# A change to a kernel

A Trainium2 kernel in raw Bass for eight cores. Each change is traced through the code before it is run; then its result is given, and at the end why.

## The inputs

From the reference program:

~~~python
D_MODEL = 1024
BATCH = 8
SEQ = 2048
DEPTH = 4
N_META = 16
EXPAND = 2
D_INNER = EXPAND * D_MODEL
POOL_WINDOWS = (2, 4, 8, 16)
N_POOL_GROUPS = len(POOL_WINDOWS)
POOL_GROUP = D_INNER // N_POOL_GROUPS
GLA_HEADS = 4
GLA_DK_TOTAL = D_INNER // 2
GLA_DK = GLA_DK_TOTAL // GLA_HEADS
GLA_DV = D_INNER // GLA_HEADS
GATE_RANK = 16
GATE_TAU = 16.0
CHUNK = 64
EPS = 1e-6
N_POOL_LAYERS = (DEPTH + 1) // 2
N_GLA_LAYERS = DEPTH // 2
GLA_IN = 2 * GLA_DK_TOTAL + 2 * D_INNER + GATE_RANK
kernel_name = "hybrid_pool_gla_meta_trunk"
def setup_inputs(seed: int = 0) -> dict:
    key = jax.random.key(seed)
    ks = jax.random.split(key, 16)
    f32 = jnp.float32
    nrm = lambda k, shape, s: jax.random.normal(k, shape, f32) * s
    return {
        "x": nrm(ks[0], (BATCH, SEQ, D_MODEL), 1.0),
        "meta": nrm(ks[1], (N_META, D_MODEL), 1.0),
        "final_norm": 1.0 + nrm(ks[2], (D_MODEL,), 0.02),
        "pool_norm": 1.0 + nrm(ks[3], (N_POOL_LAYERS, D_MODEL), 0.02),
        "pool_w_in": nrm(ks[4], (N_POOL_LAYERS, D_MODEL, 2 * D_INNER), D_MODEL ** -0.5),
        "pool_w_grp": nrm(ks[5], (N_POOL_LAYERS, N_POOL_GROUPS, POOL_GROUP, POOL_GROUP), POOL_GROUP ** -0.5),
        "pool_scale": 1.0 + nrm(ks[6], (N_POOL_LAYERS, D_INNER), 0.02),
        "pool_w_out": nrm(ks[7], (N_POOL_LAYERS, D_INNER, D_MODEL), D_INNER ** -0.5),
        "gla_norm": 1.0 + nrm(ks[8], (N_GLA_LAYERS, D_MODEL), 0.02),
        "gla_w_in": nrm(ks[9], (N_GLA_LAYERS, D_MODEL, GLA_IN), D_MODEL ** -0.5),
        "gla_w_gate2": nrm(ks[10], (N_GLA_LAYERS, GATE_RANK, GLA_DK_TOTAL), GATE_RANK ** -0.5),
        "gla_b_gate": nrm(ks[11], (N_GLA_LAYERS, GLA_DK_TOTAL), 0.1),
        "gla_head_norm": 1.0 + nrm(ks[12], (N_GLA_LAYERS, D_INNER), 0.02),
        "gla_w_out": nrm(ks[13], (N_GLA_LAYERS, D_INNER, D_MODEL), D_INNER ** -0.5),
    }
~~~

## The kernel

This version passes the check below. Parts that the changes do not touch are left out, as marked.

~~~python
from contextlib import ExitStack
import numpy as np
import concourse.bass as bass
import concourse.mybir as mybir
from concourse.bass_utils import run_bass_kernel_spmd
F32 = mybir.dt.float32
BF16 = mybir.dt.bfloat16
AF = mybir.ActivationFunctionType
ALU = mybir.AluOpType
D = 1024
SEQ = 2048
NMETA = 16
L = SEQ + NMETA
# ... lines 14 to 19 left out
BLOCKS = [(0, 144)] + [(144 + 256 * k, 256) for k in range(7)] + [(1936, 128)]
NB = len(BLOCKS)
CHUNKS = [[(0, 16), (16, 128)]] + [[(0, 128), (128, 128)]] * 7 + [[(0, 128)]]
# ... lines 23 to 29 left out
    def up(self, key, by=1):
        self.n += by
        assert key not in self.val and (self.seen is None or self.seen[key] == self.n)
        self.val[key] = self.n
        return self.sem, by
    def at(self, key):
        return self.sem, (1 if self.seen is None else self.seen[key])
# ... lines 37 to 108 left out
def program(nc, seen):
# ... lines 110 to 121 left out
    sb = lambda name, shape, dtype: E(nc.sbuf_tensor(name, shape, dtype))
    hS = sb("h", [128, 8 * L], F32)
    hB = hS[:, 0:8 * 144].rearrange("p (k n) -> p k n", k=8)
    hR = [hS[:, 8 * 144 + 1024 * i:8 * 144 + 1024 * i + 1024] for i in range(15)]
# ... lines 126 to 181 left out
    x_in = [signal("x_in%d" % b) for b in range(NB)]
# ... lines 183 to 201 left out
    hn_in = [signal("hn_in%d" % c) for c in range(2)]
# ... lines 203 to 208 left out
    def hn_ready(h, li, b):
        if b == 0:
            h.wait_ge(*hn_done.at((li, 0, 7)))
        else:
            for c in range(len(CHUNKS[b])):
                h.wait_ge(*hn_in[c].at((li, b)))
# ... lines 215 to 263 left out
    def pe(h):
# ... lines 265 to 270 left out
        def z(t, halves=(0, 1)):
            li, g, b = T[t]
            ui, s = 4 * li + g, g % 2
            c0, n = BLOCKS[b]
            pool = li % 2 == 0
            if by_token(t):
                Wz = Wt[s][2][:, :].rearrange("p (kc n) -> p kc n", kc=8)
                for c, (o, m) in enumerate(CHUNKS[b]):
                    if g == 0:
                        hn_ready(h, li, b)
                    bank(c, (sz_gated, (t, c)))
                    for kc in range(8):
                        ins = h.matmul(PS[c][:, :], lhsT=hnT[:, kc, c0 + o:c0 + o + m], rhs=Wz[:, kc, :], start=kc == 0, stop=kc == 7)
                    ins.then_inc(*z_full.up((t, c)))
                return
            for k in halves:
                if b == 0:
                    for q in ((2 * k, 2 * k + 1) if pool else range(4)):
                        h.wait_ge(*w_in[s][1 if pool else 2][q].at((ui, "z")))
                if g == 0:
                    hn_ready(h, li, b)
                bank(k, (y_gated, (t, k)) if pool else (sz_gated, (t, k)))
                pz = iview(k, n)
                for f in range(2):
                    for kc in range(8):
                        w = (Wt[s][1][:, :].rearrange("p (k kc n) -> p k kc n", k=2, kc=8)[:, k, kc, f * 128:(f + 1) * 128] if pool else
                             Wt[s][2][:, :].rearrange("p (kc n) -> p kc n", kc=8)[:, kc, (2 * k + f) * 128:(2 * k + f + 1) * 128])
                        ins = h.matmul(pz[:, f, :], lhsT=w, rhs=hnT[:, kc, c0:c0 + n], start=kc == 0, stop=kc == 7)
                ins.then_inc(*z_full.up((t, k)))
        def u(t):
            li, g, b = T[t]
            ui, s = 4 * li + g, g % 2
            c0, n = BLOCKS[b]
            Wc = Wt[s][0][:, :].rearrange("p (kc n) -> p kc n", kc=8)
            for k in range(2):
# ... lines 306 to 311 left out
                for f in range(2):
                    for kc in range(8):
                        ins = h.matmul(pu[:, f, :], lhsT=Wc[:, kc, (2 * k + f) * 128:(2 * k + f + 1) * 128], rhs=hnT[:, kc, c0:c0 + n],
                                       start=kc == 0, stop=kc == 7)
                ins.then_inc(*u_full.up((t, k)))
        def outp(t, now):
            li, g, b = T[t]
            ui, s = 4 * li + g, g % 2
            n, lo = BLOCKS[b][1], lo_of(t)
            w = n - lo
            Wo = Wt[s][2 if li % 2 == 0 else 3][:, :].rearrange("p (oc n) -> p oc n", oc=4)
            if b == 0:
                for q in range(4):
                    h.wait_ge(*(w_in[s][2][q].at((ui, "o")) if li % 2 == 0 else wo_scaled.at((ui, q))))
            if by_token(t):
                for landed in outputs_in(t):
                    h.wait_ge(*landed)
            else:
                h.wait_ge(*(f_step.at((t, "y")) if li % 2 == 0 else y_scaled.at(t)))
            for gg in range(pieces(t)):
                p = out_bank(now, gg)
                bank(p, (added, (t, gg)))
                if b > 0:
                    o = CHUNKS[b][gg // 2][0]
                    for kc in range(4):
                        ins = h.matmul(PS[p][:, :], lhsT=Y[t % 3][:, kc, o:o + 128], rhs=Wo[:, kc, 512 * (gg % 2):512 * (gg % 2) + 512], start=kc == 0, stop=kc == 3)
                    ins.then_inc(*out_full.up((t, gg)))
                    continue
                po = PS[p][:, 0:2 * w].rearrange("p (f m) -> p f m", f=2)
                for f in range(2):
                    for kc in range(4):
                        ins = h.matmul(po[:, f, :], lhsT=Wo[:, kc, (2 * gg + f) * 128:(2 * gg + f + 1) * 128], rhs=Y[t % 3][:, kc, lo:n],
                                       start=kc == 0, stop=kc == 3)
                ins.then_inc(*out_full.up((t, gg)))
        def fold(ui, mt, p):
# ... lines 347 to 349 left out
            if mt == 0:
                for q in ((2, 3) if ui == 0 else (0, 1)):
                    h.wait_ge(*w_in[1 if ui == 0 else s][2][q].at((ui, "g")))
            if mt % 4 == 0:
                for q in range(2):
                    h.wait_ge(*w_in[s][3][mt // 2 + q].at((ui, "u")))
            bank(p, (fold_out, (ui, mt)))
            for fc in range(4):
                ins = h.matmul(PS[p][:, :], lhsT=wu(s)[:, mt // 4, fc, (mt % 4) * 128:(mt % 4 + 1) * 128], rhs=wgv[:, fc, :], start=fc == 0, stop=fc == 3)
            ins.then_inc(*fold_full.up((ui, mt)))
# ... lines 360 to 365 left out
        def rank(lb, p):
            c0, n = BLOCKS[lb[1]]
# ... lines 368 to 371 left out
            for e_ in range(2):
                for q in range(4):
                    ins = h.matmul(PS[p][32 * q:32 * q + 32, 0:n], lhsT=Wglr[:, 2 * q + e_, :], rhs=hnT[:, 2 * q + e_, c0:c0 + n], start=e_ == 0, stop=e_ == 1)
            ins.then_inc(*rank_full.up(lb))
        def gates(t):
            li, g, b = T[t]
            c0, n = BLOCKS[b]
# ... lines 379 to 384 left out
            for dc in range(2):
                ins = h.matmul(pg[:, dc, :], lhsT=wg2[:, (g % 2) * 256 + dc * 128:(g % 2) * 256 + (dc + 1) * 128], rhs=glrT[:, c0:c0 + n], start=True, stop=True)
            ins.then_inc(*gate_full.up(t))
        def qk(t, which):
            li, g, b = T[t]
            ui, s = 4 * li + g, g % 2
            c0, n = BLOCKS[b]
# ... lines 392 to 401 left out
            for dc in range(2):
                for kc in range(8):
                    ins = h.matmul(pq[:, dc, :], lhsT=Wm[:, kc, dc * 128:(dc + 1) * 128], rhs=hnT[:, kc, c0:c0 + n], start=kc == 0, stop=kc == 7)
            ins.then_inc(*(k_full if which == "k" else q_full).up(t))
        def v(t, c):
            li, g, b = T[t]
            ui, s = 4 * li + g, g % 2
            c0 = BLOCKS[b][0] + CHUNKS[b][c][0]
            Wv = Wt[s][1][:, :].rearrange("p (kc n) -> p kc n", kc=8)
            if b == 0 and c == 0:
                for q in range(4):
                    h.wait_ge(*w_in[s][1][q].at((ui, "v")))
            p = (2, 4)[c]
            bank(p, (v_out, (t, c)))
            if b == 0 and c == 0:
                for e_ in range(2):
                    for q in range(4):
                        ins = h.matmul(PS[p][32 * q:32 * q + 32, :], lhsT=hnT[:, 2 * q + e_, c0:c0 + 32], rhs=Wv[:, 2 * q + e_, :], start=e_ == 0, stop=e_ == 1)
                ins.then_inc(*v_full.up((t, c)))
                return
            for kc in range(8):
                ins = h.matmul(PS[p][:, :], lhsT=hnT[:, kc, c0:c0 + 128], rhs=Wv[:, kc, :], start=kc == 0, stop=kc == 7)
            ins.then_inc(*v_full.up((t, c)))
        def att(t):
            par = t % 2
            h.wait_ge(*q_done.at(t))
            bank(3, (am_done, (t, todo(t)[-1][0])))
            for c, o, m in todo(t):
                for dc in range(2):
                    ins = h.matmul(PS[3][:, o:o + m], lhsT=keys_of(t, dc, c), rhs=qe[par][:, dc, o:o + m], start=dc == 0, stop=dc == 1)
            ins.then_inc(*att_full.up(t))
        def kv(t, c):
            li, g, b = T[t]
            if FIRST[b] + c == 16:
                return
            gc = gchunk(t, c)
            h.wait_ge(*v_out.at((t, c)))
            for dc in range(2):
                h.wait_ge(*kd_waits(t, c, dc))
                p = KV_BANK[c][dc]
                bank(p, (s_done, (t, c, dc)))
                h.matmul(PS[p][:, :], lhsT=kd[t % 2][:, dc, c, :], rhs=vb[gc % 3][:, :], start=True, stop=True).then_inc(*kv_full.up((t, c, dc)))
        def core(t, c):
            li, g, b = T[t]
            if c not in [i[0] for i in todo(t)]:
                return
            o, m = CHUNKS[b][c]
            par, gc, first = t % 2, gchunk(t, c), FIRST[b] + c == 0
            h.wait_ge(*am_done.at((t, c if b in (0, NB - 1) else 1)))
            h.wait_ge(*v_out.at((t, c)))
            if not first:
                h.wait_ge(*sb_done.at(before(t, c, 1) + (1,)))
            bank(5, (yt_done, (t, c)))
            if by_token(t):
                h.matmul(PS[5][:, :], lhsT=am[par][:, o:o + m], rhs=vb[gc % 3][:, :], start=True, stop=False)
                for dc in range(2):
                    ins = h.matmul(PS[5][:, :], lhsT=qe[par][:, dc, o:o + m], rhs=Sb[(gc + 1) % 2][dc][:, :], start=False, stop=dc == 1)
                ins.then_inc(*core_full.up((t, c)))
                return
            po = PS[5][:, 0:4 * m].rearrange("p (f m) -> p f m", f=4)
            for ec in range(4):
                ins = h.matmul(po[:, ec, :], lhsT=vb[gc % 3][:, ec * 128:(ec + 1) * 128], rhs=am[par][:, o:o + m], start=True, stop=first)
                if not first:
                    for dc in range(2):
                        ins = h.matmul(po[:, ec, :], lhsT=Sb[(gc + 1) % 2][dc][:, ec * 128:(ec + 1) * 128], rhs=qe[par][:, dc, o:o + m], start=False, stop=dc == 1)
            ins.then_inc(*core_full.up((t, c)))
        def rows(t):
            n, lo = BLOCKS[T[t][2]][1], lo_of(t)
            h.wait_ge(*os_step.at((t, len(CHUNKS[T[t][2]]) - 1, 1)))
            bank(5, (rs_step, (t, 0)))
            h.matmul(PS[5][:, lo:n], lhsT=ones[:], rhs=os_[:, lo:n], start=True, stop=True).then_inc(*row_full.up(t))
        h.wait_ge(*consts_set.at("ones"))
        for _ in range(72):
            h.matmul(PS[0][:, 0:128], lhsT=ones[:], rhs=ones[:], start=True, stop=True)
        stat((0, 0))
# ... lines 477 to 487 stand in the diff
            lb, rb = summed(t), ranked(t)
            if is_pool(t):
                if rb:
                    rank(rb, 3)
                if folds(t, 0):
                    fold(*folds(t, 0), 3)
                z(t, (0,))
                z(t, (1,))
                u(t)
                for t0 in OUT_AT.get(t, []):
                    outp(t0, t)
                if folds(t, 1):
                    fold(*folds(t, 1), 2)
                if is_gla(t + 1):
                    qk(t + 1, "k")
                    qk(t + 1, "q")
                if lb:
                    stat(lb)
            elif is_gla(t):
                z(t)
                if normed_late(t - 1):
                    rows(t - 1)
                att(t)
                v(t, 0)
                if len(CHUNKS[T[t][2]]) > 1:
                    v(t, 1)
                kv(t, 0)
                if is_gla(t + 1):
                    qk(t + 1, "k")
                if is_gla(t + 1) and T[t][2] == NB - 1:
                    qk(t + 1, "q")
                if is_gla(t + 2):
                    gates(t + 2)
                core(t, 0)
                for t0 in OUT_AT.get(t, []):
                    outp(t0, t)
                if folds(t, 0):
                    fold(*folds(t, 0), 2)
                if len(CHUNKS[T[t][2]]) > 1:
                    kv(t, 1)
                if is_gla(t + 1) and T[t][2] < NB - 1:
                    qk(t + 1, "q")
                if len(CHUNKS[T[t][2]]) > 1:
                    core(t, 1)
                if folds(t, 1):
                    fold(*folds(t, 1), 4)
                if rb:
                    rank(rb, 6)
                if lb:
                    stat(lb)
            elif t >= NT:
                for t0 in OUT_AT.get(t, []):
                    outp(t0, t)
                if lb:
                    stat(lb)
            if is_gla(t + 2) and not is_gla(t):
                gates(t + 2)
    def scalar(h):
        def sig_a(t, k):
            if k >= parts(t):
                return
            n = 256 if by_token(t) else BLOCKS[T[t][2]][1]
            h.wait_ge(*z_full.at((t, k)))
            if t > 0:
                h.wait_ge(*gate_used(t - 1, k))
# ... lines 553 to 565 left out
        def sig(t, k):
            sig_a(t, k)
            sig_b(t, k)
            sig_c(t, k)
# ... lines 570 to 583 left out
        def fold_evict(ui, mt, p):
            h.wait_ge(*fold_full.at((ui, mt)))
            h.activation(out=Wt[ui % 2][0][:, mt * 512:(mt + 1) * 512], in_=PS[p][:, :], func=AF.Copy).then_inc(*fold_out.up((ui, mt)))
        def squares(lb):
            li, b = lb
            if b > 0:
                for c, tile in tiles_in(b):
                    if li == 0:
                        h.wait_ge(*x_in[b].at(0))
                    else:
                        h.wait_ge(*added.at((TLAST(li, b), 2 * c + 1)))
                    if b == 1:
                        h.wait_ge(*stat_full.at((li, 0)))
                    elif li < 4:
                        h.wait_ge(*hn_free(hn_prev(li, b, c), c))
                    h.activation(out=hn[c][:, :], in_=tile, func=AF.Square, accum_out=nsq[:, c:c + 1]).then_inc(*nsq_done.up(lb + (c,)))
                m = len(CHUNKS[b])
                h.wait_ge(*nsq_done.at(lb + (m - 1,)))
                pb = hn_prev(li, b, 0)
                if pb:
                    h.wait_ge(*hn_row.at(pb + (len(CHUNKS[pb[1]]) - 1,)))
                h.activation(out=nrt[:, 0:m], in_=nsq[:, 0:m], func=AF.Ln, scale=1.0 / D, bias=epsc[:, 0:1]).then_inc(*nrt_step.up(lb + (0,)))
                h.wait_ge(*nrt_step.at(lb + (0,)))
                h.activation(out=nrt[:, 0:m], in_=nrt[:, 0:m], func=AF.Exp, scale=-0.5).then_inc(*nrt_step.up(lb + (1,)))
                return
            n = BLOCKS[0][1]
            hf = hnT[:, :, 0:n].bitcast(F32).rearrange("p (k a) m -> p k a m", a=2)
            if li == 0:
                h.wait_ge(*x_in[0].at(0))
            else:
                h.wait_ge(*added.at((TLAST(li, 0), 3)))
                for c in range(2):
                    h.wait_ge(*hn_free((li - 1, 8 - c), c))
            h.activation(out=sqA[:, :, 0:n], in_=hB[:, 0:4, :], func=AF.Square).then_inc(*sq_done.up(lb + (0,)))
            h.activation(out=hf, in_=hB[:, 4:8, :].rearrange("p k (a m) -> p k a m", a=2), func=AF.Square).then_inc(*sq_done.up(lb + (1,)))
# ... lines 619 to 625 left out
            h.activation(out=r, in_=r, func=AF.Ln, scale=1.0 / D, bias=epsc[:, 0:1]).then_inc(*rstd_step.up(lb + (0,)))
            h.wait_ge(*rstd_step.at(lb + (0,)))
            h.activation(out=r, in_=r, func=AF.Exp, scale=-0.5).then_inc(*rstd_step.up(lb + (1,)))
        def rank_evict(lb, p):
            c0, n = BLOCKS[lb[1]]
            h.wait_ge(*rank_full.at(lb))
            h.activation(out=glrT[:, c0:c0 + n], in_=PS[p][:, 0:n], func=AF.Copy).then_inc(*rank_out.up(lb))
        def gates1(t):
            li, g, b = T[t]
            n = BLOCKS[b][1]
            pg = iview(2, n)
            h.wait_ge(*gate_full.at(t))
            if t == 9 * 4:
                h.wait_ge(*nbias_set.at(0))
            if is_gla(t - 1):
                h.wait_ge(*scan_done.at(t - 1))
            for dc in range(2):
                i = li // 2 * 8 + g * 2 + dc
                h.activation(out=la[:, dc, 0:n], in_=pg[:, dc, :], func=AF.Exp, scale=-1.0, bias=nbias[:, i:i + 1]).then_inc(*gate_exp.up((t, dc)))
            h.wait_ge(*gate_exp.at((t, 1)))
            h.activation(out=la[:, :, 0:n], in_=la[:, :, 0:n], func=AF.Ln, bias=1.0).then_inc(*gate_ln.up(t))
        def gates2(t):
            n = BLOCKS[T[t][2]][1]
            h.wait_ge(*scan_done.at(t))
            if is_gla(t - 1):
                h.wait_ge(*k_done.at(t - 1))
            h.activation(out=Ek[:, :, 0:n], in_=Eq[:, :, 0:n], func=AF.Exp, scale=1.0 / 16).then_inc(*ek_done.up(t))
            h.activation(out=Eq[:, :, 0:n], in_=Eq[:, :, 0:n], func=AF.Exp, scale=-1.0 / 16).then_inc(*eq_done.up(t))
        def v_evict(t, c):
            h.wait_ge(*v_full.at((t, c)))
            if T[t][1:] == (0, 0) and c == 0:
                h.wait_ge(*f_step.at((t - 1, "y")))
            if before(t, c, 3):
                h.wait_ge(*core_full.at(core_near(t, c, 3)))
            h.activation(out=vb[gchunk(t, c) % 3][:, :], in_=PS[(2, 4)[c]][:, :], func=AF.Copy).then_inc(*v_out.up((t, c)))
        def square_out(t, c):
            if c not in [i[0] for i in todo(t)]:
                return
            m = CHUNKS[T[t][2]][c][1]
            h.wait_ge(*core_full.at((t, c)))
            if by_token(t):
                if normed_late(t - 1):
                    h.wait_ge(*y_scaled.at(t - 1))
                elif parts(t - 1) > c:
                    h.wait_ge(*y_in[(t - 1) % 2][c].at(t - 1))
                h.activation(out=yT[c][:, :], in_=PS[5][:, :], func=AF.Square, accum_out=ssq[:, c:c + 1]).then_inc(*o2_done.up((t, c)))
                h.wait_ge(*o2_done.at((t, c)))
                if parts(t - 1) > c and by_token(t - 1):
                    h.wait_ge(*yt_done.at((t - 1, c)))
                h.activation(out=rt[:, c:c + 1], in_=ssq[:, c:c + 1], func=AF.Ln, scale=1.0 / 512, bias=epsc[:, 0:1]).then_inc(*rt_step.up((t, c, 0)))
                h.wait_ge(*rt_step.at((t, c, 0)))
                h.activation(out=rt[:, c:c + 1], in_=rt[:, c:c + 1], func=AF.Exp, scale=-0.5).then_inc(*rt_step.up((t, c, 1)))
                return
            po = PS[5][:, 0:4 * m].rearrange("p (f m) -> p f m", f=4)
            if o2_prev(t, c):
                h.wait_ge(*os_step.at(o2_prev(t, c) + (0,)))
            h.activation(out=o2[:, :, 0:m], in_=po, func=AF.Square).then_inc(*o2_done.up((t, c)))
        def row_a(t):
            n, lo = BLOCKS[T[t][2]][1], lo_of(t)
            h.wait_ge(*row_full.at(t))
            h.activation(out=rs[:, lo:n], in_=PS[5][:, lo:n], func=AF.Ln, scale=1.0 / 512, bias=epsc[:, 0:1]).then_inc(*rs_step.up((t, 0)))
        def row_b(t):
            n, lo = BLOCKS[T[t][2]][1], lo_of(t)
            h.wait_ge(*rs_step.at((t, 0)))
            h.activation(out=rs[:, lo:n], in_=rs[:, lo:n], func=AF.Exp, scale=-0.5).then_inc(*rs_step.up((t, 1)))
        squares((0, 0))
# ... lines 692 to 709 stand in the diff
        u_evict(2, 0)
        u_evict(2, 1)
        sig(2, 0)
        sig(2, 1)
        squares((0, 4))
        for t in range(OPEN, NT + FLUSH):
            sq, lb, nb, rb = squared(t), summed(t), scaled(t), ranked(t)
            if nb:
                rstd(nb)
            if is_gla(t + 1) and not is_gla(t - 1):
                gates1(t + 1)
            if is_pool(t):
                if rb:
                    rank_evict(rb, 3)
                if folds(t, 0):
                    fold_evict(*folds(t, 0), 3)
                sig(t, 0)
                sig(t, 1)
                if lb:
                    high(lb)
                if is_gla(t + 1):
                    gates2(t + 1)
                u_evict(t, 0)
                u_evict(t, 1)
                if folds(t, 1):
                    fold_evict(*folds(t, 1), 2)
                if sq:
                    squares(sq)
            elif is_gla(t):
                sig(t, 0)
                sig_a(t, 1)
                if normed_late(t - 1):
                    row_a(t - 1)
                sig_b(t, 1)
                if normed_late(t - 1):
                    row_b(t - 1)
                sig_c(t, 1)
                v_evict(t, 0)
                if len(CHUNKS[T[t][2]]) > 1:
                    v_evict(t, 1)
                if is_gla(t + 1):
                    gates2(t + 1)
                if lb:
                    high(lb)
                if is_gla(t + 2):
                    gates1(t + 2)
                square_out(t, 0)
                if sq:
                    squares(sq)
                if folds(t, 0):
                    fold_evict(*folds(t, 0), 2)
                if len(CHUNKS[T[t][2]]) > 1:
                    square_out(t, 1)
                if folds(t, 1):
                    fold_evict(*folds(t, 1), 4)
                if rb:
                    rank_evict(rb, 6)
            elif t >= NT:
                if lb:
                    high(lb)
                if sq:
                    squares(sq)
    def vector(h):
        def gate_y(t, k):
            n = BLOCKS[T[t][2]][1]
# ... lines 775 to 778 left out
        def mean(t):
            li, g, b = T[t]
            n, w = BLOCKS[b][1], win(t)
            F = chain_out(t)
            y = Y[t % 3][:, :, 0:n]
            h.wait_ge(*chain.at((t, last_chain(t))))
            if w == 2:
                h.wait_ge(*y_gated.at((t, 1)))
                h.scalar_tensor_tensor(out=y, in0=F[:, :, 16:16 + n], scalar=0.5, in1=y, op0=ALU.mult, op1=ALU.mult).then_inc(*f_step.up((t, "y")))
                return
            if b == 0:
                if t == 0:
                    h.wait_ge(*iw_in.at(0))
                u = GROUPS[li // 2][g]
                iw = invw[:, u * 16:u * 16 + 16].unsqueeze(1).to_broadcast([128, 4, 16])
                h.tensor_tensor(out=F[:, :, 16:32], in0=F[:, :, 16:32], in1=iw, op=ALU.mult).then_inc(*f_step.up((t, "first")))
                h.wait_ge(*f_step.at((t, "first")))
            h.scalar_tensor_tensor(out=F[:, :, 16:16 + n], in0=F[:, :, 16:16 + n], scalar=1.0 / w, in1=U[t % 2][:, :, 16:16 + n],
                                   op0=ALU.mult, op1=ALU.subtract).then_inc(*f_step.up((t, "f")))
            h.wait_ge(*f_step.at((t, "f")))
            h.tensor_tensor(out=y, in0=F[:, :, 16:16 + n], in1=y, op=ALU.mult).then_inc(*f_step.up((t, "y")))
# ... lines 800 to 822 left out
        def level(lb, cs=(0, 1)):
            li, b = lb
            for c, tile in tiles_in(b):
                if c not in cs:
                    continue
                h.wait_ge(*nrt_step.at(lb + (1,)))
                if b == 1 and c == 0:
                    h.wait_ge(*grow_in.at(li))
                h.scalar_tensor_tensor(out=hn[c][:, :] if li < 4 else tile, in0=tile, scalar=nrt[:, c:c + 1], in1=grow[:, :],
                                       op0=ALU.mult, op1=ALU.mult).then_inc(*hn_row.up(lb + (c,)))
# ... lines 833 to 875 left out
                h.wait_ge(*core_full.at((t - 2, todo(t - 2)[-1][0])))
            if n == 256:
                h.tensor_tensor(out=am[t % 2][:, 0:n], in0=PS[3][:, 0:n], in1=tri[:, 0:n], op=ALU.mult).then_inc(*am_done.up((t, 1)))
            else:
                for c, o, m in todo(t):
                    h.tensor_tensor(out=am[t % 2][:, o:o + m], in0=PS[3][:, o:o + m], in1=tri4[:, :] if b == 0 and c == 0 else tri[:, 0:m], op=ALU.mult).then_inc(*am_done.up((t, c)))
        def scale_k(t):
            n = BLOCKS[T[t][2]][1]
            h.wait_ge(*k_full.at(t))
            h.wait_ge(*ek_done.at(t))
            if is_gla(t - 2) and T[t - 2][2] < NB - 1:
                for c in range(len(CHUNKS[T[t - 2][2]])):
                    for dc in range(2):
                        h.wait_ge(*kd_waits(t - 2, c, dc))
            if T[t][2] == 0:
                k4 = ke[t % 2][:, :, 128:256].rearrange("p d (r s) -> p d r s", r=4)
                h.memset(k4[:, :, :, 16:32], 0.0)
                for dc in range(2):
                    h.tensor_tensor(out=k4[:, dc, :, 0:16], in0=iview(k_bank(t), n)[:, dc, 0:16].unsqueeze(1).to_broadcast([128, 4, 16]),
                                    in1=Ek[:, dc, 0:16].unsqueeze(1).to_broadcast([128, 4, 16]), op=ALU.mult)
                h.tensor_tensor(out=ke[t % 2][:, :, 0:128], in0=iview(k_bank(t), n)[:, :, 16:144], in1=Ek[:, :, 16:144], op=ALU.mult).then_inc(*k_done.up(t))
                return
            h.tensor_tensor(out=ke[t % 2][:, :, 0:n], in0=iview(k_bank(t), n), in1=Ek[:, :, 0:n], op=ALU.mult).then_inc(*k_done.up(t))
        def scale_q(t):
            n = BLOCKS[T[t][2]][1]
            h.wait_ge(*q_full.at(t))
            h.wait_ge(*eq_done.at(t))
            h.scalar_tensor_tensor(out=qe[t % 2][:, :, 0:n], in0=iview(1, n), scalar=0.0625, in1=Eq[:, :, 0:n], op0=ALU.mult, op1=ALU.mult).then_inc(*q_done.up(t))
        def state(t, c):
            b = T[t][2]
            if FIRST[b] + c == 16:
                return
            b1 = before(t, c, 1) if FIRST[b] + c else None
            for dc in range(2):
                p = KV_BANK[c][dc]
                h.wait_ge(*kv_full.at((t, c, dc)))
                if before(t, c, 1):
                    pc = before(t, c, 1) if FIRST[T[before(t, c, 1)[0]][2]] + before(t, c, 1)[1] < 16 else before(t, c, 2)
                    h.wait_ge(*sb_done.at(pc + (dc,)))
                if b1 is None:
                    h.tensor_copy(out=S[dc][:, :], in_=PS[p][:, :]).then_inc(*s_done.up((t, c, dc)))
                else:
                    h.scalar_tensor_tensor(out=S[dc][:, :], in0=S[dc][:, :], scalar=el[b1[0] % 4][:, dc, b1[1]:b1[1] + 1], in1=PS[p][:, :],
                                           op0=ALU.mult, op1=ALU.add).then_inc(*s_done.up((t, c, dc)))
        def gate_out(t, c):
            if c not in [i[0] for i in todo(t)]:
                return
            o, m = CHUNKS[T[t][2]][c]
            if by_token(t):
                h.wait_ge(*rt_step.at((t, c, 1)))
                h.wait_ge(*sz_gated.at((t, c)))
                h.scalar_tensor_tensor(out=yT[c][:, :], in0=PS[5][:, :], scalar=rt[:, c:c + 1], in1=zt[c][:, :],
                                       op0=ALU.mult, op1=ALU.mult).then_inc(*yt_done.up((t, c)))
                return
            po = PS[5][:, 0:4 * m].rearrange("p (f m) -> p f m", f=4)
            h.wait_ge(*o2_done.at((t, c)))
            h.wait_ge(*sz_gated.at((t, 1)))
            if is_gla(t - 1):
                for landed in outputs_in(t - 1):
                    h.wait_ge(*landed)
            h.tensor_tensor(out=yt[:, :, o:o + m], in0=po, in1=Y[t % 3][:, :, o:o + m], op=ALU.mult).then_inc(*yt_done.up((t, c)))
        h.memset(ones[:], 1.0).then_inc(*consts_set.up("ones"))
        h.memset(epsc[:], EPS).then_inc(*consts_set.up("eps"))
        norm_sums(h, (0, 0))
        split_low(h, (0, 0))
        normalize((0, 0), range(8))
# ... lines 942 to 956 stand in the diff
        gate_y(2, 0)
        gate_y(2, 1)
        for t in range(OPEN, NT + FLUSH):
            lb, vb_ = scaled(t), leveled(t)
            if is_gla(t + 1):
                scan(t + 1)
            early = is_pool(t - 1) and (lag(t - 1) == 1 or is_gla(t))
            if early and not (is_pool(t) and lb):
                mean(t - 1)
            if is_pool(t):
                if lb:
                    normalize(lb, range(8))
                    if early:
                        mean(t - 1)
                if vb_:
                    level(vb_)
                gate_y(t, 0)
                gate_y(t, 1)
                adds = [(t0, gg) for t0 in OUT_AT.get(t, []) for gg in range(pieces(t0))]
                for i, (t0, gg) in enumerate(adds):
                    if i == len(adds) // 2 and is_pool(t - 1) and not early:
                        mean(t - 1)
                    add(t0, gg, out_bank(t, gg))
                if not adds and is_pool(t - 1) and not early:
                    mean(t - 1)
                if is_gla(t + 1):
                    scale_k(t + 1)
                    scale_q(t + 1)
            elif is_gla(t):
                if lb:
                    normalize(lb, range(4))
                if vb_:
                    level(vb_, (0,))
                mask(t)
                gate_sz(t, 0)
                if lb:
                    normalize(lb, range(4, 8))
                if vb_:
                    level(vb_, (1,))
                gate_sz(t, 1)
                state(t, 0)
                if is_gla(t + 1):
                    scale_k(t + 1)
                if is_gla(t + 1) and T[t][2] == NB - 1:
                    scale_q(t + 1)
                adds = [(t0, gg) for t0 in OUT_AT.get(t, []) for gg in range(pieces(t0))]
                for t0, gg in adds[:1]:
                    add(t0, gg, out_bank(t, gg))
                gate_out(t, 0)
                for t0, gg in adds[1:]:
                    add(t0, gg, out_bank(t, gg))
                if len(CHUNKS[T[t][2]]) > 1:
                    state(t, 1)
                if is_gla(t + 1) and T[t][2] < NB - 1:
                    scale_q(t + 1)
                if len(CHUNKS[T[t][2]]) > 1:
                    gate_out(t, 1)
            elif t >= NT:
                for t0 in OUT_AT.get(t, []):
                    for gg in range(pieces(t0)):
                        add(t0, gg, out_bank(t, gg))
                if vb_:
                    level(vb_)
    def TLAST(li, b):
        return 36 * (li - 1) + 27 + b
    def hn_free(lb, c):
        return hn_in[c].at(lb)
# ... lines 1024 to 1048 left out
    def pool(h):
        def wload(ui, what, q):
            s = ui % 2
            p, col = (POOL_PART if (ui // 4) % 2 == 0 else GLA_PART)[what]
            h.dma_start(out=Wt[s][p][:, 1024 * q:1024 * q + 1024],
                        in_=wpack[ui][:, col + 1024 * q:col + 1024 * q + 1024]).then_inc(*w_in[s][p][q].up((ui, what), 16))
# ... lines 1055 to 1078 left out
                if is_pool(t - 2):
                    h.wait_ge(*f_step.at((t - 2, "y")))
                if is_pool(t - 1) and chain_out(t - 1) is F:
                    h.wait_ge(*f_step.at((t - 1, "y")))
                h.tensor_tensor(out=F[:, :, 16:e_], in0=Ut[:, :, 15:e_ - 1], in1=Ut[:, :, 16:e_], op=ALU.subtract).then_inc(*chain.up((t, "d")))
                if b == 0:
                    h.wait_ge(*chain.at((t, "d")))
                    h.memset(F[:, :, 16:17], 0.0).then_inc(*chain.up((t, "d0")))
                return
            bufs = {"SA": SA, "SB": SB, "U": Ut}
            steps = {4: [("SA", "U", 14, 1), ("SB", "SA", 16, 2)],
                     8: [("SA", "U", 10, 1), ("SB", "SA", 12, 2), ("SA", "SB", 16, 4)],
                     16: [("SA", "U", 2, 1), ("SB", "SA", 4, 2), ("SA", "SB", 8, 4), ("SB", "SA", 16, 8)]}[w]
            if w == 8 and b % 2:
                bufs["SA"], bufs["SB"] = SB, SA
            for i, (dst, src, a, d) in enumerate(steps):
                if is_pool(t - 1) and i < 2 and bufs[dst] is chain_out(t - 1):
                    h.wait_ge(*f_step.at((t - 1, "y")))
                if i:
                    h.wait_ge(*chain.at((t, i - 1)))
                h.tensor_tensor(out=bufs[dst][:, :, a:e_], in0=bufs[src][:, :, a:e_], in1=bufs[src][:, :, a - d:e_ - d], op=ALU.add).then_inc(*chain.up((t, i)))
        def scale_y(t):
            n, lo = BLOCKS[T[t][2]][1], lo_of(t)
            h.wait_ge(*rs_step.at((t, 1)))
            h.wait_ge(*yt_done.at((t, todo(t)[-1][0])))
            h.tensor_tensor(out=Y[t % 3][:, :, lo:n], in0=yt[:, :, lo:n], in1=rs[:, lo:n].unsqueeze(1).to_broadcast([128, 4, n - lo]), op=ALU.mult).then_inc(*y_scaled.up(t))
        def scale_wo(t, q):
            li, g, b = T[t]
            s = g % 2
            w = Wt[s][3][:, 1024 * q:1024 * q + 1024]
            h.wait_ge(*w_in[s][3][q].at((4 * li + g, "o")))
            h.tensor_scalar(out=w, in0=w, scalar1=hnorm(li // 2, 4 * g + q), scalar2=None, op0=ALU.mult).then_inc(*wo_scaled.up((4 * li + g, q)))
        def keep_el(t):
            h.wait_ge(*eq_done.at(t))
            if is_gla(t - 4) and T[t - 4][2] < NB - 1:
                h.wait_ge(*(s_done.at((t - 3, 0, 1)) if T[t - 3][2] < NB - 1 else sb_done.at((t - 4, 1, 1))))
            for c, (o, m) in enumerate(CHUNKS[T[t][2]]):
                h.tensor_copy(out=el[t % 4][:, :, c:c + 1], in_=Eq[:, :, o + m - 1:o + m]).then_inc(*el_done.up((t, c)))
        def state(t, c):
            b = T[t][2]
            if FIRST[b] + c == 16:
                return
            if core_near(t, c, 1):
                h.wait_ge(*core_full.at(core_near(t, c, 1)))
            if c == 0:
                h.wait_ge(*el_done.at((t, len(CHUNKS[b]) - 1)))
            for dc in range(2):
                h.wait_ge(*s_done.at((t, c, dc)))
                h.tensor_scalar(out=Sb[gchunk(t, c) % 2][dc][:, :], in0=S[dc][:, :], scalar1=el[t % 4][:, dc, c:c + 1], scalar2=None,
                                op0=ALU.mult).then_inc(*sb_done.up((t, c, dc)))
        def row_sums(t, c):
            if c not in [i[0] for i in todo(t)]:
                return
            o, m = CHUNKS[T[t][2]][c]
            h.wait_ge(*o2_done.at((t, c)))
            if o2_prev(t, c):
                h.wait_ge(*os_step.at(o2_prev(t, c) + (1,)))
            h.tensor_tensor(out=o2s[:, :, 0:m], in0=o2[:, 0:2, 0:m], in1=o2[:, 2:4, 0:m], op=ALU.add).then_inc(*os_step.up((t, c, 0)))
            h.wait_ge(*os_step.at((t, c, 0)))
            h.tensor_tensor(out=os_[:, o:o + m], in0=o2s[:, 0, 0:m], in1=o2s[:, 1, 0:m], op=ALU.add).then_inc(*os_step.up((t, c, 1)))
        def load_weights(t):
            for ui, what, q in loads(t):
                if ui > 1:
                    h.wait_ge(*out_end(9 * (ui - 2) + NB - 1))
                if what == "o" and (ui // 4) % 2 == 0 or ui == 1 and what == "g":
                    h.wait_ge(*fold_full.at((ui if what == "o" else 0, 7)))
# ... lines 1145 to 1165 stand in the diff
        for t in range(OPEN):
            load_weights(t)
            halo_copy(t)
            chain_sums(t)
        for t in range(OPEN, NT + FLUSH):
            sq, lb = squared(t), summed(t)
            sq = sq if sq and sq[1] == 0 else None
            if normed_late(t - 1):
                scale_y(t - 1)
            load_weights(t)
            if is_gla(t) and T[t][2] == 0:
                if t == 9 * 4:
                    h.wait_ge(*vec_in.at(0))
                for q in range(4):
                    scale_wo(t, q)
            if is_pool(t):
                halo_copy(t)
                if is_gla(t + 1):
                    keep_el(t + 1)
                if lb:
                    split_low(h, lb)
                chain_sums(t)
                if sq:
                    norm_sums(h, sq)
            elif is_gla(t):
                if lb:
                    split_low(h, lb)
                state(t, 0)
                if is_gla(t + 1):
                    keep_el(t + 1)
                if normed_late(t):
                    row_sums(t, 0)
                if sq:
                    norm_sums(h, sq)
                if len(CHUNKS[T[t][2]]) > 1:
                    state(t, 1)
                if normed_late(t):
                    row_sums(t, 1)
            if 0 <= t < NT:
                li, g, b = T[t]
                if li % 2 == 0 and (g, b) == (1, 0):
                    if li == 0:
                        h.dma_start(out=tri[:], in_=cst[:, 0:256]).then_inc(*tri_in.up(0, 16))
                        h.dma_start(out=tri4[:], in_=cst[:, 320:336]).then_inc(*tri4_in.up(0, 16))
                    else:
                        h.wait_ge(*gate_full.at(9 * 8 - 1))
                    h.dma_start(out=Wglr[:, :, :], in_=wglrp[li // 2].rearrange("p (kc n) -> p kc n", kc=8)).then_inc(*wglr_in.up(li // 2, 16))
                    for k in range(2):
                        h.dma_start(out=wg2[:, k * 256:(k + 1) * 256], in_=wg2p[li // 2][:, k * 256:(k + 1) * 256]).then_inc(*wg2_in[k].up((li + 1, k), 16))
                if li % 2 == 1 and g < 2 and b == 7:
                    h.wait_ge(*gate_full.at(t + 1))
                    h.dma_start(out=wg2[:, g * 256:(g + 1) * 256], in_=wg2p[li // 2][:, (g + 2) * 256:(g + 3) * 256]).then_inc(*wg2_in[g].up((li, g + 2), 16))
    def sync(h):
        def level_out(lb):
            li, b = lb
            for c, tile in tiles_in(b):
                h.wait_ge(*hn_row.at(lb + (c,)))
                if li < 4:
                    c0 = BLOCKS[b][0] + CHUNKS[b][c][0]
                    h.dma_start_transpose(out=hnT[:, :, c0:c0 + 128], in_=hn[c][:, :]).then_inc(*hn_in[c].up(lb, 16))
                else:
                    o0 = 8 * 128 + 1024 * (2 * (b - 1) + c)
                    h.dma_start(out=out[:, o0:o0 + 1024], in_=tile).then_inc(*stored[b].up(c, 16))
            if b == NB - 1 and li < 4:
                h.dma_start(out=grow[:], in_=growp[li + 1]).then_inc(*grow_in.up(li + 1, 16))
        h.dma_start(out=gT[:], in_=gainT[:, :]).then_inc(*consts_in.up(0, 16))
        h.dma_start(out=hS[:, 0:8 * 144], in_=x[:, 0:8 * 144]).then_inc(*x_in[0].up(0, 16))
        h.dma_start(out=grow[:], in_=growp[0]).then_inc(*grow_in.up(0, 16))
        h.dma_start(out=vec[:], in_=vecp[:, :]).then_inc(*vec_in.up(0, 16))
        h.dma_start(out=invw[:], in_=cst[:, 256:320]).then_inc(*iw_in.up(0, 16))
        level_out((0, 1))
        level_out((0, 2))
        level_out((0, 3))
        for b in range(5, NB):
            c0, n = BLOCKS[b]
            h.wait_ge(*x_in[b - 2].at(0))
            h.dma_start(out=hS[:, 8 * c0:8 * (c0 + n)], in_=x[:, 8 * c0:8 * (c0 + n)]).then_inc(*x_in[b].up(0, 16))
# ... lines 1243 to 1294 left out
def prep_inputs(x, meta, final_norm, pool_norm, pool_w_in, pool_w_grp, pool_scale, pool_w_out,
# ... lines 1296 to 1338 left out
    xs, mt = f(x), f(meta)
    xr = []
    for b in range(xs.shape[0]):
        full = np.concatenate([mt, xs[b]], axis=0)
# ... lines 1343 to 1360 left out
~~~

## The check

Each version is built for the chip and then run in the instruction-level simulator with its race detector on. The run must end, and the outputs must be finite and agree with the reference within bounds. A version can fail by a data race, a semaphore race, a deadlock, NaN or inf, wrong values, a read of memory that it has not written, or a refusal by the build. The simulator fills memory that was never written with NaN and refuses most reads of bytes that still belong to an earlier tile.

## Change 1, to the kernel above

~~~diff
--- before.py
+++ after.py
@@ -477,11 +477,11 @@
         for mt in range(8):
             fold(0, mt, mt)
         u(0)
+        z(0)
         u(1)
-        z(0)
         z(1)
+        outp(0, 2)
         u(2)
-        outp(0, 2)
         z(2)
         outp(1, 2)
         for t in range(OPEN, NT + FLUSH):
@@ -692,18 +692,16 @@
         high((0, 0))
         h.wait_ge(*consts_set.at("eps"))
         rstd((0, 0))
-        for mt in range(4):
+        for mt in range(8):
             fold_evict(0, mt, mt)
         squares((0, 1))
-        for mt in range(4, 8):
-            fold_evict(0, mt, mt)
         u_evict(0, 0)
         u_evict(0, 1)
-        squares((0, 2))
+        sig(0, 0)
+        sig(0, 1)
         u_evict(1, 0)
         u_evict(1, 1)
-        sig(0, 0)
-        sig(0, 1)
+        squares((0, 2))
         sig(1, 0)
         sig(1, 1)
         squares((0, 3))
@@ -942,15 +940,15 @@
         level((0, 1))
         h.wait_ge(*vec_in.at(0))
         h.tensor_scalar(out=nbias[:], in0=vec[:, 64:80], scalar1=-1.0, scalar2=None, op0=ALU.mult).then_inc(*nbias_set.up(0))
-        level((0, 2))
         gate_y(0, 0)
         gate_y(0, 1)
         mean(0)
+        level((0, 2))
         gate_y(1, 0)
         gate_y(1, 1)
-        mean(1)
         for gg in range(4):
             add(0, gg, out_bank(2, gg))
+        mean(1)
         level((0, 3))
         for gg in range(4):
             add(1, gg, out_bank(2, gg))
@@ -1145,21 +1143,23 @@
                 wload(ui, what, q)
         for q in range(2):
             h.dma_start(out=Wt[1][2][:, 2048 + 1024 * q:3072 + 1024 * q], in_=wpack[0][:, 1024 * q:1024 * q + 1024]).then_inc(*w_in[1][2][2 + q].up((0, "g"), 16))
-        wload(0, "u", 0)
-        wload(0, "u", 1)
-        h.dma_start(out=hS[:, 8 * 144:8 * 400], in_=x[:, 8 * 144:8 * 400]).then_inc(*x_in[1].up(0, 16))
-        wload(0, "u", 2)
-        wload(0, "u", 3)
-        wload(0, "z", 0)
-        wload(0, "z", 1)
-        h.dma_start(out=hS[:, 8 * 400:8 * 656], in_=x[:, 8 * 400:8 * 656]).then_inc(*x_in[2].up(0, 16))
-        wload(0, "z", 2)
-        wload(0, "z", 3)
+        def xload(b):
+            c0, n = BLOCKS[b]
+            h.dma_start(out=hS[:, 8 * c0:8 * (c0 + n)], in_=x[:, 8 * c0:8 * (c0 + n)]).then_inc(*x_in[b].up(0, 16))
+        for q in range(4):
+            wload(0, "u", q)
+        xload(1)
+        for q in range(4):
+            wload(0, "z", q)
+        for c in range(2):
+            h.wait_ge(*hn_in[c].at((0, 1)))
+        xload(2)
         for q in range(4):
             wload(0, "o", q)
-        for b in range(3, 5):
-            c0, n = BLOCKS[b]
-            h.dma_start(out=hS[:, 8 * c0:8 * (c0 + n)], in_=x[:, 8 * c0:8 * (c0 + n)]).then_inc(*x_in[b].up(0, 16))
+        for c in range(2):
+            h.wait_ge(*hn_in[c].at((0, 2)))
+        xload(3)
+        xload(4)
         h.memset(seg[:], 1.0).then_inc(*seg_set.up(1))
         h.wait_ge(*seg_set.at(1))
         h.memset(seg[:, :].rearrange("p (s m) -> p s m", s=4)[:, :, 0:1], 0.0).then_inc(*seg_set.up(0))
~~~

### Trace

1. The hunks in order, without judgement.
 - Tensor queue: the opening changes from u(0), u(1), z(0), z(1), u(2), outp(0,2), z(2), outp(1,2) to u(0), z(0), u(1), z(1), outp(0,2), u(2), z(2), outp(1,2). It touches the PSUM banks of u, z and outp, and `u_full`, `z_full`, `out_full`.
 - Scalar queue: all eight `fold_evict` come before `squares((0, 1))`; `sig(0, *)` comes before `u_evict(1, *)`; `squares((0, 2))` comes after `u_evict(1, *)`. It touches `fold_out`, `nsq`, `nrt`, `hn`.
 - Vector queue: `level((0, 2))` moves from before `gate_y(0, 0)` to after `mean(0)`; `mean(1)` moves after the four `add(0, ...)`.
 - Pool queue: the x loads become `xload(b)`. Waits on `hn_in[c].at((0, 1))` precede `xload(2)`, and waits on `hn_in[c].at((0, 2))` precede `xload(3)` and `xload(4)`. The region is `hS` columns 8*c0 to 8*(c0+n).

2. Tensor hunk. z(0) with g == 0 and b == 0 waits for `hn_done.at((li, 0, 7))`, from `normalize((0, 0), range(8))`, which stands ahead of this hunk's vector work. It also waits for the z weights, now loaded by Pool before any new wait. Each z half calls `bank(k, (y_gated, (t, k)))` before its matmuls. The body of `bank` is left out, but z(0) follows the folds into banks 0 and 1, whose release is `fold_out`, issued on the scalar queue before the sigmoids. u(1) waits on `hn_in` of block 1. Is there a cycle in outp(0,2) now standing before u(2)? It waits for `f_step.at((t, "y"))`, that is, mean(0) on the vector queue. mean(0) needs `y_gated` of t = 0 and `chain` of t = 0, neither of which needs u(2). The tensor order alone closes no loop.

3. Scalar hunk. `squares((0, 1))` waits on `x_in[1]` and `stat_full.at((li, 0))`. Pool issues xload(1) right after the four u loads and waits on nothing new before it; `stat((0, 0))` precedes the folds on the tensor queue. The eight evictions need only the folds, which need "g" and "u" weights, all issued early. So `squares((0, 1))` runs and `nrt_step` of (0,1) is produced. `sig(0, *)` needs `z_full` of t = 0, which now precedes u(1), so scalar does not wait for something the tensor queue holds behind u(1)'s eviction. `u_evict(1, *)` needs u(1), which needs block 1 of hnT.
 Does `squares((0, 2))` overwrite a live buffer? For b == 2 it waits `hn_free(hn_prev(li, b, c), c)`, which resolves to `hn_in[c]` of the earlier block, so hn[c] is written only after the transpose has landed. Before `nrt` is rewritten it waits on `hn_row` of the previous block, which is the reader of the old `nrt`. That closes the overwrite question.

4. Pool loads. `xload` is defined before its first call, and `x_in[b].up(0, 16)` has one increment per b. The values for b = 1..4: (c0, n) = (144, 256), (400, 256), (656, 256), (912, 256). The columns 8*144:8*400 and 8*400:8*656 are what the removed lines wrote. Sync still loads b = 5.. after `x_in[b - 2]`, so every block has one loader. Addresses close at once.

5. First new wait: `hn_in[c].at((0, 1))` on Pool, before `xload(2)`. Its producer is sync's `level_out((0, 1))`, which waits on `hn_row` (0,1,c), from `level((0, 1))` on vector. That level is ahead of gate_y(0) and mean(0), and needs `nrt_step` (0,1,1) and `grow_in.at(0)`. Step 3 shows that squares (0,1) needs only work that Pool has already issued. `grow` comes from sync, before level_out. This wait can be met, so Pool proceeds through `xload(2)` and the four "o" loads.

6. Second new wait: `hn_in[c].at((0, 2))` on Pool, before `xload(3)`. Backwards from it:
 - `hn_in[c]` of (0,2) comes from sync's `level_out((0, 2))`: `h.wait_ge(*hn_row.at(lb + (c,)))`, then the transpose.
 - `hn_row` of (0,2,c) comes only from `level((0, 2))` on vector, two increments for c = 0, 1. With (0,1) having given 1 and 2, the values needed are 3 and 4.
 - On the vector queue `level((0, 2))` now stands behind `mean(0)`.
 - `mean(0)` begins, for any window, with `h.wait_ge(*chain.at((t, last_chain(t))))` with t = 0.
 Who increments `chain` for t = 0?

7. The printed increments of `chain` are `chain.up((t, "d"))`, `chain.up((t, "d0"))` and `chain.up((t, i))`, all inside `def pool(h)`, on Pool's own `h`. They are reached through
 `for t in range(OPEN): load_weights(t); halo_copy(t); chain_sums(t)`.
 That loop follows the hunk: the order on Pool is u loads, xload(1), z loads, wait (0,1), xload(2), o loads, wait (0,2), xload(3), xload(4), the seg memsets, then the loop. Thus chain_sums(0) lies behind the wait on `hn_in` (0,2).

8. Could the key be reached some other way? The head of `chain_sums` and the body of `last_chain` are left out. Whichever window t = 0 has, w == 2 signals "d" (and "d0" for b == 0) and the others signal step indices, all from this Pool function. `up` asserts a key is signalled once, and a value read by `at` in the second build is the count reached at that key, at least 1. The count starts from nothing with no Pool chain work issued before the loop. The vector calls printed for the opening contain no chain work, so `mean(0)` cannot pass early.

9. The cycle with values: Pool waits for `hn_in[0]` and `hn_in[1]` of (0,2); sync waits for `hn_row` at 3; vector sits in mean(0) waiting for `chain` of t = 0; `chain` needs Pool past its wait. Every edge is an instruction order within one queue or a semaphore wait. A Pool wait ahead of chain_sums(0) in the same instruction stream holds it back: the Trainium skill's architecture page gives each engine its own instruction stream and program counter, synchronised only through semaphores. DMA speed or semaphore timing cannot change it.

10. How did the old order avoid this? `level((0, 2))` stood before gate_y(0) and mean(0), and Pool's x loads had no hn waits, so Pool reached chain_sums(0) freely. Either move alone would leave the loop open: the new wait with level early, or the late level without the wait. The pair closes it.

11. Remaining place: `add(0, ...)` before `mean(1)` on vector. Adds need outp(0,2), which needs `f_step` (0,"y") and bank releases; mean(1) needs chain of t = 1. outp(0,2) does not need mean(1), so no second cycle appears in the printed lines. In any case this part is never reached.

12. Weighing: no overwrite was found before the block in the printed lines, and the wait for (0,2) sits in a cycle of Pool, sync and vector that holds on every schedule. The tensor queue then stalls too, at outp(0,2) waiting for `f_step` of t = 0. The forecast is that the run never ends, with a deadlock in the opening.

Verdict before the run: it deadlocks (chance of passing: 2 in 100).

### Result

The version deadlocked.

~~~text
DeadlockException: Deadlock detected!
simulate(): machine quiescent with 5 timeline(s) still parked — deadlock:
  Core 0: SP waits for DVE, DVE waits for PL, PL waits for SP.
  Core 0: SP is stuck at I-29290 (EventSemaphore, just before kernel.py:1225): hn_row (Sem224) is 2 and must be >= 3. DVE I-22215 (TensorScalarPtr, kernel.py:829) would add 1, but comes 4 instructions after I-22211, where DVE is stuck; 72 more instructions would add to it.
  Core 0: DVE is stuck at I-22211 (EventSemaphore, just before kernel.py:785): chain (Sem202) is 0 and must be >= 2. PL I-26946 (TensorTensor, kernel.py:1081) would add 1, but comes 10 instructions after I-26936, where PL is stuck; 181 more instructions would add to it.
  Core 0: PL is stuck at I-26936 (EventSemaphore, just before kernel.py:1148): hn_in0 (Sem226) is 16 and must be >= 32. SP I-29291 (DmaTransposeAnt, kernel.py:1225) would add 16, but comes 1 instruction after I-29290, where SP is stuck; 30 more instructions would add to it.
  Core 0: ACT is stuck at I-16951 (EventSemaphore, just before kernel.py:582): halo (Sem201) is 0 and must be >= 1. PL I-26943 (Memset, kernel.py:1060) would add 1, but comes 7 instructions after I-26936, where PL is stuck; 71 more instructions would add to it.
  Core 0: PE is stuck at I-361 (EventSemaphore, just before kernel.py:343): f_step (Sem191) is 0 and must be >= 1. DVE I-22213 (TensorScalarPtr, kernel.py:785) would add 1, but comes 2 instructions after I-22211, where DVE is stuck; 131 more instructions would add to it.
~~~

## Trying a fix

Step 9 found it: hn_row 2 of 3, chain 0 of 2, hn_in0 16 of 32. ACT's halo wait bars moving only level((0, 2)): squares((0, 2)) follows both evictions. Pool must run halo_copy and chain_sums for 0 and 1 first, yet xload(3) must precede chain_sums(2).

~~~diff
--- before.py
+++ after.py
@@ -1157,8 +1157,4 @@
         for q in range(4):
             wload(0, "o", q)
-        for c in range(2):
-            h.wait_ge(*hn_in[c].at((0, 2)))
-        xload(3)
-        xload(4)
         h.memset(seg[:], 1.0).then_inc(*seg_set.up(1))
         h.wait_ge(*seg_set.at(1))
@@ -1168,4 +1164,9 @@
             halo_copy(t)
             chain_sums(t)
+            if t == 1:
+                for c in range(2):
+                    h.wait_ge(*hn_in[c].at((0, 2)))
+                xload(3)
+                xload(4)
         for t in range(OPEN, NT + FLUSH):
             sq, lb = squared(t), summed(t)
~~~

Pool serves both early evictions and mean(0) before it waits, so squares((0, 2)) and level((0, 2)) can complete. The chain work of t = 1 likely needs the eviction of u(1), which does not need block 2. Blocks 3 and 4 still load before t = 2, where squares((0, 3)) precedes u_evict(2). No count changes. Left-out waits in bank, halo_copy and load_weights remain the main risk, with a race hidden by the deadlock the smaller one. Chance of passing: 85 in 100.

The patched version passed the check.

The run confirms that the patched order ends cleanly; it was not run on a chip. The patch cures the cycle and keeps the gate on block 2. "For 0 and 1 first" asks for more than the messages show: `mean(0)` needs only `chain` of t = 0, and the parked scalar wait asks for `halo` 1, the first increment, which Pool's t = 0 work makes. That the evictions of t = 1 ask for no more cannot be read, since their waits are left out. That `xload(3)` "must precede chain_sums(2)" rests partly on printed code: `squares((0, 3))` waits for `x_in[3]` and stands before `u_evict(2, 0)`. The wait of `chain_sums(2)` for that eviction is in left-out lines and is inferred.

## Why change 1 failed

A count cannot be awaited on a queue that still holds, further down, work on which its producer depends. The Trainium skill's architecture page gives each engine its own stream, joined to others only by semaphores. Before the change, Pool's x loads had no `hn_in` waits, and `level((0, 2))` and `squares((0, 2))` stood before the work that needs Pool's loop. No schedule breaks the cycle, so a chip running this program would hang too (not run).

The trace in hindsight. The forecast before the first run was right and the cause is the real one. Steps 6 and 7 decided it and hold. Step 10 is too strong: with the scalar hunk in place the new wait would deadlock even with `level((0, 2))` early, because `squares((0, 2))` now stands behind the evictions of t = 0 and 1, and the scalar queue was parked on `halo` from Pool. Step 8's doubt about the left-out head of `chain_sums` is settled by the message, and step 12's stall of the tensor queue is confirmed. Steps 2 and 3 leaned on the left-out bodies of `bank` and `hn_prev`, and step 3 did not see the `halo` wait, since its line is left out. The patched version shows that the late `level((0, 2))` and the gated x loads can stay together once Pool's early chain work comes first.

To carry over. When a change adds a wait to one queue and moves the awaited work later on another, follow that work's new predecessors back to their producers, and check that none is issued on the waiting queue after the wait.
